# Start-up of the first projection: first weight tile in two halves, low parts of the first two tiles on the vector engine, warm-up matmuls and a new matmul order for the first output

A Trainium2 kernel in raw Bass, reviewed for correctness before it was run.

## The reference

~~~python
import jax, jax.numpy as jnp
from jax import lax
import numpy as np
D_MODEL = 1024
BATCH = 1
SEQ = 512
DEPTH = 2
N_MIXERS = 2
N_POOL_LAYERS = (DEPTH + N_MIXERS - 1) // N_MIXERS
N_MLA_LAYERS = DEPTH // N_MIXERS
EXPAND = 2
POOL_WIDTH = EXPAND * D_MODEL
POOL_WINDOWS = (2, 4, 8, 16)
N_POOL_GROUPS = len(POOL_WINDOWS)
POOL_GROUP = POOL_WIDTH // N_POOL_GROUPS
N_HEADS = 16
QK_NOPE_DIM = 128
QK_ROPE_DIM = 64
QK_HEAD_DIM = QK_NOPE_DIM + QK_ROPE_DIM
V_HEAD_DIM = 128
Q_LORA_RANK = 384
KV_LORA_RANK = 256
MLA_WIDTH = N_HEADS * V_HEAD_DIM
MLA_IN_WIDTH = Q_LORA_RANK + KV_LORA_RANK + QK_ROPE_DIM + MLA_WIDTH
ROPE_THETA = 10000.0
Q_BLOCK = 128
EPS = 1e-6
def rmsnorm(x, g):
    xf = x.astype(jnp.float32)
    inv = lax.rsqrt(jnp.mean(xf * xf, axis=-1, keepdims=True) + EPS)
    return (xf * inv).astype(x.dtype) * g
def causal_window_mean(u, w):
    S = u.shape[1]
    cs = jnp.cumsum(u.astype(jnp.float32), axis=1)
    shifted = jnp.pad(cs, ((0, 0), (w, 0), (0, 0)))[:, :S]
    count = jnp.minimum(jnp.arange(1, S + 1), w).astype(jnp.float32)
    return ((cs - shifted) / count[None, :, None]).astype(u.dtype)
def pool_layer(x, norm_g, w_in, w_group, scale, w_out):
    B, S, _ = x.shape
    h = rmsnorm(x, norm_g)
    uz = h @ w_in
    u, z = uz[..., :POOL_WIDTH], uz[..., POOL_WIDTH:]
    ug = u.reshape(B, S, N_POOL_GROUPS, POOL_GROUP)
    pooled = jnp.stack([causal_window_mean(ug[:, :, g], w)
                        for g, w in enumerate(POOL_WINDOWS)], axis=2) - ug
    mixed = jnp.einsum('bsgc,gcd->bsgd', pooled, w_group).reshape(B, S, POOL_WIDTH) * scale
    y = mixed * jax.nn.silu(z)
    return x + y @ w_out
def rope_tables(positions, dtype):
    inv_freq = 1.0 / (ROPE_THETA ** (jnp.arange(0, QK_ROPE_DIM, 2, dtype=jnp.float32) / QK_ROPE_DIM))
    ang = positions.astype(jnp.float32)[..., None] * inv_freq
    return jnp.cos(ang).astype(dtype), jnp.sin(ang).astype(dtype)
def apply_rope(t, cos, sin):
    half = QK_ROPE_DIM // 2
    t1, t2 = t[..., :half], t[..., half:]
    return jnp.concatenate([t1 * cos - t2 * sin, t2 * cos + t1 * sin], axis=-1)
def causal_mla_attention(q_nope, q_rope, k_nope, k_rope, v):
    B, S, H, _ = q_nope.shape
    nb = S // Q_BLOCK
    scale = QK_HEAD_DIM ** -0.5
    key_pos = jnp.arange(S)
    def to_blocks(t):
        return t.reshape(B, nb, Q_BLOCK, *t.shape[2:]).swapaxes(0, 1)
    def one_block(args):
        qn, qr, start = args
        s = (jnp.einsum('bqhd,bkhd->bhqk', qn, k_nope)
             + jnp.einsum('bqhr,bkr->bhqk', qr, k_rope)).astype(jnp.float32) * scale
        q_pos = start + jnp.arange(Q_BLOCK)
        mask = q_pos[:, None] >= key_pos[None, :]
        s = jnp.where(mask, s, jnp.finfo(jnp.float32).min)
        p = jax.nn.softmax(s, axis=-1).astype(v.dtype)
        return jnp.einsum('bhqk,bkhd->bqhd', p, v)
    starts = jnp.arange(nb, dtype=jnp.int32) * Q_BLOCK
    out = lax.map(one_block, (to_blocks(q_nope), to_blocks(q_rope), starts))
    return out.swapaxes(0, 1).reshape(B, S, H, V_HEAD_DIM)
def mla_layer(x, cos, sin, norm_g, w_in, q_norm_g, w_q_b, kv_norm_g, w_kv_b, w_out):
    B, S, _ = x.shape
    h = rmsnorm(x, norm_g)
    proj = h @ w_in
    o1 = Q_LORA_RANK
    o2 = o1 + KV_LORA_RANK
    o3 = o2 + QK_ROPE_DIM
    q_lat, kv_lat, k_rope, z = proj[..., :o1], proj[..., o1:o2], proj[..., o2:o3], proj[..., o3:]
    q = (rmsnorm(q_lat, q_norm_g) @ w_q_b).reshape(B, S, N_HEADS, QK_HEAD_DIM)
    q_nope, q_rope = q[..., :QK_NOPE_DIM], q[..., QK_NOPE_DIM:]
    kv = (rmsnorm(kv_lat, kv_norm_g) @ w_kv_b).reshape(B, S, N_HEADS, QK_NOPE_DIM + V_HEAD_DIM)
    k_nope, v = kv[..., :QK_NOPE_DIM], kv[..., QK_NOPE_DIM:]
    q_rope = apply_rope(q_rope, cos[:, :, None, :], sin[:, :, None, :])
    k_rope = apply_rope(k_rope, cos, sin)
    o = causal_mla_attention(q_nope, q_rope, k_nope, k_rope, v)
    y = o.reshape(B, S, MLA_WIDTH) * jax.nn.silu(z)
    return x + y @ w_out
def first_inputs(seed: int = 0) -> dict:
    key = jax.random.key(seed)
    ks = jax.random.split(key, 16)
    nrm = jax.random.normal
    Lp, Lm = N_POOL_LAYERS, N_MLA_LAYERS
    x = nrm(ks[0], (BATCH, SEQ, D_MODEL), jnp.float32)
    positions = jnp.broadcast_to(jnp.arange(SEQ, dtype=jnp.int32)[None, :], (BATCH, SEQ))
    return {
        "x": x,
        "positions": positions,
        "pool_norm": 1.0 + 0.02 * nrm(ks[1], (Lp, D_MODEL), jnp.float32),
        "pool_w_in": nrm(ks[2], (Lp, D_MODEL, 2 * POOL_WIDTH), jnp.float32) * D_MODEL ** -0.5,
        "pool_w_group": nrm(ks[3], (Lp, N_POOL_GROUPS, POOL_GROUP, POOL_GROUP), jnp.float32) * POOL_GROUP ** -0.5,
        "pool_scale": 1.0 + 0.02 * nrm(ks[4], (Lp, POOL_WIDTH), jnp.float32),
        "pool_w_out": nrm(ks[5], (Lp, POOL_WIDTH, D_MODEL), jnp.float32) * POOL_WIDTH ** -0.5,
        "mla_norm": 1.0 + 0.02 * nrm(ks[6], (Lm, D_MODEL), jnp.float32),
        "mla_w_in": nrm(ks[7], (Lm, D_MODEL, MLA_IN_WIDTH), jnp.float32) * D_MODEL ** -0.5,
        "mla_q_norm": 1.0 + 0.02 * nrm(ks[8], (Lm, Q_LORA_RANK), jnp.float32),
        "mla_w_q_b": nrm(ks[9], (Lm, Q_LORA_RANK, N_HEADS * QK_HEAD_DIM), jnp.float32) * Q_LORA_RANK ** -0.5,
        "mla_kv_norm": 1.0 + 0.02 * nrm(ks[10], (Lm, KV_LORA_RANK), jnp.float32),
        "mla_w_kv_b": nrm(ks[11], (Lm, KV_LORA_RANK, N_HEADS * (QK_NOPE_DIM + V_HEAD_DIM)), jnp.float32) * KV_LORA_RANK ** -0.5,
        "mla_w_out": nrm(ks[12], (Lm, MLA_WIDTH, D_MODEL), jnp.float32) * MLA_WIDTH ** -0.5,
        "final_norm": 1.0 + 0.02 * nrm(ks[13], (D_MODEL,), jnp.float32),
    }
def first_block(x, positions, pool_norm, pool_w_in, pool_w_group, pool_scale, pool_w_out,
              mla_norm, mla_w_in, mla_q_norm, mla_w_q_b, mla_kv_norm, mla_w_kv_b, mla_w_out,
              final_norm):
    cos, sin = rope_tables(positions, x.dtype)
    for i in range(DEPTH):
        j = i // N_MIXERS
        if i % N_MIXERS == 0:
            x = pool_layer(x, pool_norm[j], pool_w_in[j], pool_w_group[j], pool_scale[j], pool_w_out[j])
        else:
            x = mla_layer(x, cos, sin, mla_norm[j], mla_w_in[j], mla_q_norm[j], mla_w_q_b[j],
                          mla_kv_norm[j], mla_w_kv_b[j], mla_w_out[j])
    return rmsnorm(x, final_norm)
DEPTH_2 = 1
CHUNK = 64
SGU_CHUNK = 128
HEAD_DIM = 64
D_ATTN = D_MODEL // 2
N_ATTN_HEADS = D_ATTN // HEAD_DIM
D_SGU = D_MODEL // 2
SGU_GROUP_DIM = 64
N_SGU_GROUPS = D_SGU // SGU_GROUP_DIM
D_MIX = D_ATTN + D_SGU
D_IN = 3 * D_ATTN + N_ATTN_HEADS + 2 * D_SGU
D_FF = -(-8 * D_MODEL // (3 * 256)) * 256
def rms_norm(x, g):
    xf = x.astype(jnp.float32)
    y = xf * lax.rsqrt(jnp.mean(xf * xf, axis=-1, keepdims=True) + EPS)
    return (y * g.astype(jnp.float32)).astype(x.dtype)
def layer_norm(x, g, b):
    xf = x.astype(jnp.float32)
    mu = jnp.mean(xf, axis=-1, keepdims=True)
    xc = xf - mu
    y = xc * lax.rsqrt(jnp.mean(xc * xc, axis=-1, keepdims=True) + EPS)
    return (y * g.astype(jnp.float32) + b.astype(jnp.float32)).astype(x.dtype)
def forgetting_attention(q, k, v, log_f):
    B, S, H, Dh = q.shape
    nb = S // Q_BLOCK
    c_bhs = jnp.cumsum(log_f, axis=1).transpose(0, 2, 1)
    q_blocks = q.reshape(B, nb, Q_BLOCK, H, Dh).transpose(1, 0, 2, 3, 4)
    cq_blocks = c_bhs.reshape(B, H, nb, Q_BLOCK).transpose(2, 0, 1, 3)
    starts = jnp.arange(nb, dtype=jnp.int32) * Q_BLOCK
    key_pos = jnp.arange(S, dtype=jnp.int32)
    scale = Dh ** -0.5
    def one_block(args):
        qb, cqb, start = args
        s = jnp.einsum('bqhd,bkhd->bhqk', qb, k).astype(jnp.float32) * scale
        s = s + cqb[..., :, None] - c_bhs[..., None, :]
        q_pos = start + jnp.arange(Q_BLOCK, dtype=jnp.int32)
        causal = key_pos[None, :] <= q_pos[:, None]
        s = jnp.where(causal, s, -jnp.inf)
        p = jax.nn.softmax(s, axis=-1).astype(v.dtype)
        return jnp.einsum('bhqk,bkhd->bqhd', p, v)
    out = lax.map(one_block, (q_blocks, cq_blocks, starts))
    return out.transpose(1, 0, 2, 3, 4).reshape(B, S, H * Dh)
def spatial_gating(z, ln_g, ln_b, w_s, b_s):
    B, S, _ = z.shape
    zu, zv = jnp.split(z, 2, axis=-1)
    zv = layer_norm(zv, ln_g, ln_b)
    nc = S // SGU_CHUNK
    zv = zv.reshape(B, nc, SGU_CHUNK, N_SGU_GROUPS, SGU_GROUP_DIM)
    pos = jnp.arange(SGU_CHUNK, dtype=jnp.int32) // CHUNK
    mask = (pos[None, :] <= pos[:, None]).astype(w_s.dtype)
    w = w_s * mask[None]
    mixed = jnp.einsum('gij,bcjgd->bcigd', w, zv) + b_s.T[None, None, :, :, None]
    return zu * mixed.reshape(B, S, D_SGU)
def second_inputs(seed: int = 0) -> dict:
    key = jax.random.key(seed)
    ks = jax.random.split(key, 14)
    f32 = jnp.float32
    nrm = lambda k, shape, s: jax.random.normal(k, shape, f32) * s
    head_bias = jnp.linspace(1.0, 5.0, N_ATTN_HEADS, dtype=f32)
    return {
        'x': jax.random.normal(ks[0], (BATCH, SEQ, D_MODEL), f32),
        'mix_norm_g': 1.0 + nrm(ks[1], (DEPTH_2, D_MODEL), 0.05),
        'w_in': nrm(ks[2], (DEPTH_2, D_MODEL, D_IN), D_MODEL ** -0.5),
        'b_f': head_bias[None, :] + nrm(ks[3], (DEPTH_2, N_ATTN_HEADS), 0.1),
        'sgu_ln_g': 1.0 + nrm(ks[4], (DEPTH_2, D_SGU), 0.05),
        'sgu_ln_b': nrm(ks[5], (DEPTH_2, D_SGU), 0.02),
        'w_s': nrm(ks[6], (DEPTH_2, N_SGU_GROUPS, SGU_CHUNK, SGU_CHUNK), 0.5 * SGU_CHUNK ** -0.5),
        'b_s': 1.0 + nrm(ks[7], (DEPTH_2, N_SGU_GROUPS, SGU_CHUNK), 0.1),
        'out_norm_g': 1.0 + nrm(ks[8], (DEPTH_2, D_MIX), 0.05),
        'w_out': nrm(ks[9], (DEPTH_2, D_MIX, D_MODEL), D_MIX ** -0.5),
        'ffn_norm_g': 1.0 + nrm(ks[10], (DEPTH_2, D_MODEL), 0.05),
        'w_gate_up': nrm(ks[11], (DEPTH_2, D_MODEL, 2 * D_FF), D_MODEL ** -0.5),
        'w_down': nrm(ks[12], (DEPTH_2, D_FF, D_MODEL), D_FF ** -0.5),
        'final_norm_g': 1.0 + nrm(ks[13], (D_MODEL,), 0.05),
    }
def second_block(x, mix_norm_g, w_in, b_f, sgu_ln_g, sgu_ln_b, w_s, b_s, out_norm_g, w_out,
              ffn_norm_g, w_gate_up, w_down, final_norm_g):
    B, S, _ = x.shape
    for l in range(DEPTH_2):
        xn = rms_norm(x, mix_norm_g[l])
        h = xn @ w_in[l]
        q, k, v, f_logit, z = jnp.split(
            h, [D_ATTN, 2 * D_ATTN, 3 * D_ATTN, 3 * D_ATTN + N_ATTN_HEADS], axis=-1)
        q = q.reshape(B, S, N_ATTN_HEADS, HEAD_DIM)
        k = k.reshape(B, S, N_ATTN_HEADS, HEAD_DIM)
        v = v.reshape(B, S, N_ATTN_HEADS, HEAD_DIM)
        log_f = jax.nn.log_sigmoid(f_logit.astype(jnp.float32) + b_f[l].astype(jnp.float32))
        attn = forgetting_attention(q, k, v, log_f)
        sgu = spatial_gating(jax.nn.gelu(z, approximate=False),
                             sgu_ln_g[l], sgu_ln_b[l], w_s[l], b_s[l])
        merged = jnp.concatenate(
            [rms_norm(attn, out_norm_g[l, :D_ATTN]), rms_norm(sgu, out_norm_g[l, D_ATTN:])], axis=-1)
        x = x + merged @ w_out[l]
        xn = rms_norm(x, ffn_norm_g[l])
        gate, up = jnp.split(xn @ w_gate_up[l], 2, axis=-1)
        x = x + (jax.nn.silu(gate) * up) @ w_down[l]
    return rms_norm(x, final_norm_g)
def setup_inputs(seed=0):
    out = dict(first_inputs(seed))
    for name, value in second_inputs(seed + 1).items():
        if name != "x":
            out[name + "_2"] = value
    return out
def reference(
    x, positions, pool_norm, pool_w_in, pool_w_group, pool_scale, pool_w_out, mla_norm,
    mla_w_in, mla_q_norm, mla_w_q_b, mla_kv_norm, mla_w_kv_b, mla_w_out, final_norm,
    mix_norm_g_2, w_in_2, b_f_2, sgu_ln_g_2, sgu_ln_b_2, w_s_2, b_s_2, out_norm_g_2, w_out_2,
    ffn_norm_g_2, w_gate_up_2, w_down_2, final_norm_g_2,
):
    x = first_block(
        x, positions, pool_norm, pool_w_in, pool_w_group, pool_scale, pool_w_out, mla_norm,
        mla_w_in, mla_q_norm, mla_w_q_b, mla_kv_norm, mla_w_kv_b, mla_w_out, final_norm,
    )
    return second_block(
        x, mix_norm_g_2, w_in_2, b_f_2, sgu_ln_g_2, sgu_ln_b_2, w_s_2, b_s_2, out_norm_g_2,
        w_out_2, ffn_norm_g_2, w_gate_up_2, w_down_2, final_norm_g_2,
    )
_drawn_inputs = setup_inputs
def setup_inputs(seed=0):
    import zlib
    import numpy as np
    out = dict(_drawn_inputs(seed))
    spreads = {}
    factors = {'pool_norm': 3.101,
     'pool_scale': 4.881,
     'mla_norm': 8.0,
     'mla_q_norm': 8.0,
     'mla_kv_norm': 8.0,
     'sgu_ln_g_2': 5.489,
     'sgu_ln_b_2': 32.084}
    for name, (base, spread) in spreads.items():
        noise = np.random.default_rng([zlib.crc32(name.encode()), seed]).standard_normal(out[name].shape)
        drawn = base * np.exp(spread * noise) if base else spread * noise
        out[name] = __import__('jax').numpy.asarray(drawn.astype(out[name].dtype))
    for name, factor in factors.items():
        out[name] = (out[name] * factor).astype(out[name].dtype)
    return out
~~~

## The kernel before

This version passed the check below.

Parts that the change does not touch are left out, as marked.

~~~python
from contextlib import ExitStack
import numpy as np
import concourse.bass as bass
from concourse import mybir
P = 128
S = 512
NB = S // P
D = 1024
DC = D // P
POOL_W = 2048
WINDOWS = (2, 4, 8, 16)
PAD = max(WINDOWS)
PC = POOL_W // P
PG = PC // len(WINDOWS)
POOL_ORDER = [PG * (len(WINDOWS) - 1 - n % len(WINDOWS)) + n // len(WINDOWS) for n in range(PC)]
HEADS, NOPE, ROPE, VD = 16, 128, 64, 128
HALF = ROPE // 2
QC, KC = 384 // P, 256 // P
LC = QC + KC
MLA_SCALE = float(NOPE + ROPE) ** -0.5
GH = P // HALF
GROUPS = HEADS // GH
FOX_HEADS, FOX_D = 8, 64
FOX_PAIRS = FOX_HEADS // 2
D_ATTN = FOX_HEADS * FOX_D
SGU_G, SGU_D = 8, 64
D_SGU = SGU_G * SGU_D
AC = D_ATTN // P
SC = D_SGU // P
SGU_HALF = 64
FF = 2816
FC = FF // P
EPS = 1e-6
ZN = PC - 3
MASKED = -1e30
LARGEST = 3e38
ROW = [P * b * (b + 1) // 2 for b in range(NB + 1)]
COLUMN = [sum(S - P * c for c in range(b)) for b in range(NB + 1)]
SCORE_BANK = (0, 0, 1, 2)
SCORE_AT = (0, P, 0, 0)
TWO_PI = 6.283185307179586
TWO_PI_PARTS = (6.28125, 0.0019340515136718750, 1.2556659146e-06)
ROUNDER = 12582912.0
COLUMN_SIZES = (("pool_norm", DC), ("pool_scale", PC), ("mla_norm", DC), ("q_norm", QC), ("kv_norm", KC),
                ("final_norm", DC), ("mix_norm", DC), ("out_norm", DC), ("ffn_norm", DC),
                ("b_s", SGU_G), ("inv_freq", 1), ("rope_sign", 1))
COLUMNS = {name: sum(n for _, n in COLUMN_SIZES[:i]) for i, (name, _) in enumerate(COLUMN_SIZES)}
N_COLUMNS = sum(n for _, n in COLUMN_SIZES)
TILE_SIZES = (("pool_u", PC), ("pool_z", PC), ("pool_group", PC * PG // 8), ("pool_out", PC), ("mla_in", LC + 1 + ZN + 1),
              ("heads", 5 * GROUPS - 1), ("mla_late", PC - ZN), ("mla_out", PC), ("mix", 20),
              ("mix_out", DC), ("ffn_up", 2 * FC), ("ffn_down", FC))
TILE = {name: sum(n for _, n in TILE_SIZES[:i]) for i, (name, _) in enumerate(TILE_SIZES)}
N_TILES = sum(n for _, n in TILE_SIZES)
MIX = (("q", 0), ("k", 0), ("z", 0), ("z", 1), ("v", 0), ("v", 1), ("v", 2), ("v", 3), ("q", 1), ("k", 1),
       ("q", 2), ("k", 2), ("z", 2), ("z", 3), ("q", 3), ("k", 3), ("z", 4), ("z", 5), ("z", 6), ("z", 7))
MIXED = {unit: TILE["mix"] + i for i, unit in enumerate(MIX)}
QUARTER = D_SGU // 2
GATED = QUARTER + FOX_HEADS
WIDE = 4 * GATED
WIDE_TILES = (MIXED["z", 0], MIXED["z", 1])
QK_BANK = (0, 1, 5, 4, 6, 7, 6, 7)
V_BANK = (0, 1, 6, 7)
SGU_BANK = (0, 1, 2, 0)
ATTN_BANK = (6, 7, 3, 4, 1, 2, 0, 5)
SGU_OUT_BANK = (3, 4, 1, 2, 0, 5, 6, 7)
RING = 4
RAW = 2
HALF_D = D // 2
AHEAD = RING - 1
GROUP_TILES = ((("k", 0), ("rope", 0), ("rope", 1)), (("k", 1), ("q", 0), ("q", 1)), (("k", 2), ("q", 2)),
               (("k", 3), ("q", 3)), tuple(("v", b) for b in range(NB)))
UNITS = [(kind, g, j) for g in range(GROUPS) for tile in GROUP_TILES for kind, j in tile]
UNIT = {u: i for i, u in enumerate(UNITS)}
UNIT_BANK = [(4 + i) % 8 for i in range(10)] + [6, 7, 5, 6] + [6 + i % 2 for i in range(14, len(UNITS))]
CHUNKS_OF = {"k": KC, "q": QC, "rope": QC}
ZX_PARTS = ((108, 3), (143, 3), (72, 1), (64, 1))
OUT_BANK = {"pool_out": 4, "mla_out": 7}
ZX_AT = [(i, c) for i, (_, n) in enumerate(ZX_PARTS) for c in range(n)]
# ... lines 79 to 83 left out
EARLY = LC + 1 + ZN - 3
# ... lines 85 to 117 left out
def build(nc, x_in, stream, columns, counts_in, positions, rows_in, w_s, stream_wide, spill, xg_spill, out):
    f32, f32r, i32 = mybir.dt.float32, mybir.dt.float32r, mybir.dt.int32
    ACT = mybir.ActivationFunctionType
    ALU = mybir.AluOpType
    X = mybir.AxisListType.X
    ctx = ExitStack()
    with ctx:
        def sem(name):
            return ctx.enter_context(nc.semaphore(name))
        def sb(name, shape, dtype=f32):
            return ctx.enter_context(nc.sbuf_tensor(name, shape, dtype))
        def place(kib, name, shape, dtype=f32):
            with ExitStack() as s:
                if kib:
                    s.enter_context(nc.sbuf_tensor(f"below_{name}", [P, int(kib * 256)], f32))
                return s.enter_context(nc.sbuf_tensor(name, shape, dtype))
# ... lines 134 to 212 left out
        attn_inv, mixed = place(74, "attn_inv", [P, S]), place(76, "mixed", [P, 2, S])
        ffn_xg_hi, ffn_xg_lo = (place(104 + 16 * i, f"ffn_xg_{i}", [P, DC, S], f32r) for i in range(2))
        ffn_sq, ffn_sqsum = place(136, "ffn_sq", [P, 2, S]), place(140, "ffn_sqsum", [P, S])
        act_hi, act_lo = (place(16 + 44 * i, f"act_{i}", [P, FC, S], f32r) for i in range(2))
        gated, up = place(142, "gated", [P, 2, S]), place(146, "up", [P, 2, S])
        fin_junk, gain_row = place(104, "fin_junk", [P, S]), place(150, "gain_row", [P, D])
        y_out = place(106, "y_out", [P, NB, D])
        fin_sq, fin_inv = place(154, "fin_sq", [P, NB, 2]), place(154.125, "fin_inv", [P, NB])
        bank = [ctx.enter_context(nc.psum_tensor(f"bank{b}", [P, S], f32)) for b in range(8)]
        MEAN_BANK = 7
        def col(name, k=0):
            at = COLUMNS[name] + k
            return cols[:, at:at + 1]
        tile_loaded = [sem(f"tile_loaded_{i}") for i in range(RAW)]
        tile_hi, tile_lo, tile_used = sem("tile_hi"), sem("tile_lo"), sem("tile_used")
        cols_in, small_in, ln_in = sem("cols_in"), sem("small_in"), sem("ln_in")
        patterns, made = sem("patterns"), sem("made")
        x_loaded = [sem(f"x_loaded_{i}") for i in range(4)]
        common = sem("norm_mean"), sem("norm_prepared"), sem("norm_inv"), sem("xg_hi_done"), sem("xg_lo_done")
        norm = {n: NormSemaphores(sem, n, before, DC * i, common)
                for i, (n, before) in enumerate((("pool", 0), ("mla", 1), ("mix", 2), ("ffn", 4)))}
        steps = sem("dve_steps")
        asteps = sem("act_steps")
        in_evac, pooled_ready = sem("in_evac"), sem("pooled_ready")
        pooled_hi_done, pooled_lo_done = sem("pooled_hi_done"), sem("pooled_lo_done")
        z_silu = sem("z_silu")
        half_tile = sem("half_tile")
        y_ready = sem("y_ready")
        y_hi_done, y_lo_done = sem("y_hi_done"), sem("y_lo_done")
        chunk_done = sem("chunk_done")
        pos_in, angle_ready, table_done = sem("pos_in"), sem("angle_ready"), sem("table_done")
# ... lines 244 to 281 left out
        def wait_unit(engine, u):
            if ends_tile(u):
                engine.wait_ge(tile_used, unit_tile(u) + 1)
            else:
                engine.wait_ge(unit_done, sum(not ends_tile(o) for o in UNITS[:UNIT[u] + 1]))
        def by_scalar(u):
            return u[0] == "rope" and u[1] > 0 and u[2] == 1
        def evacuated(u):
            return sum(not by_scalar(o) for o in UNITS[:UNIT[u] + 1])
        def hi_units(u):
            return sum(o[0] != "rope" for o in UNITS[:UNIT[u] + 1])
        def store(engine, i):
            b, half = divmod(i, 2)
            c = slice(HALF_D * half, HALF_D * (half + 1))
            engine.wait_ge(out_ready, i + 1)
            engine.dma_start(out[:, b, c], y_out[:, b, c]).then_inc(stored, 16)
        block = ctx.enter_context(nc.Block())
        @block.sync
        def _(sp):
            sp.dma_start(raw[:, 0, 0:D], stream[0]).then_inc(tile_loaded[0], 16)
            for i in range(4):
                sp.dma_start(x[:, 2 * i:2 * i + 2, :], x_in[:, 2 * i:2 * i + 2, :]).then_inc(x_loaded[i], 16)
            sp.dma_start(raw[:, 1, 0:D], stream[1]).then_inc(tile_loaded[1], 16)
            def load(turn, j):
                if not starts(turn, j, RAW):
                    sp.wait_ge(tile_lo, turn * RING + (j - RAW + 1))
                    if isinstance(turn, int) and j in WIDE_TILES:
                        sp.dma_start(raw[:, j % RAW, :], stream_wide[j - WIDE_TILES[0]]).then_inc(tile_loaded[j % RAW], 16)
                    else:
                        sp.dma_start(raw[:, j % RAW, 0:D], stream[turn * RING + j]).then_inc(tile_loaded[j % RAW], 16)
            def rope_rows(g, part, halves):
                if part == 0:
                    sp.wait_ge(turned_hi_done, 2 * g + 2)
                else:
                    sp.wait_ge(turned_lo_done, 2 * g + 2)
                for i in halves:
                    source, at = (turned_hi, turned_lo)[part], HALF * (2 * part + i)
                    for h in range(GH):
                        sp.dma_start(plain(rope_q[at:at + HALF, g % 2, h, :]),
                                     plain(source[HALF * h:HALF * h + HALF, i, :])).then_inc(rope_q_in, 16)
            def reload(i):
                first, n = ZX_AT.index((i, 0)), ZX_PARTS[i][1]
                sp.dma_start(plain(zx[i][:]), xg_spill[:, first:first + n, :, :]).then_inc(zx_back, 16)
            for turn, j in sweep(sp, TILE["heads"]):
                load(turn, j)
# ... lines 327 to 332 left out
            load(0, TILE["heads"] + 5 * GROUPS + 1)
            sp.wait_ge(mla.scores, 3 * 12)
            sp.wait_ge(zx_spilled, 32)
            sp.wait_ge(rope_q_in, 256 * GROUPS)
            for i in range(3):
                reload(i)
            load(0, TILE["heads"] + 5 * GROUPS + 2)
            sp.wait_ge(tile_used, group_tile(GROUPS - 1, GH) + 1)
            reload(3)
            def stack_head(h):
                pair, rows, slot = h // 2, slice(FOX_D * (h % 2), FOX_D * (h % 2 + 1)), plain(stacked[:, h % 2])
                sp.wait_ge(qk_lo, 2 * pair + 2)
                if h == 0:
                    sp.wait_ge(c_ready, 1)
                    sp.wait_ge(stacked_ones, 1)
                if h >= 2:
                    sp.wait_ge(fox.scores, 3 * (h - 1))
                for at, which, source in ((0, 0, fq_hi), (FOX_D, 0, fq_lo), (0, 1, fq_hi), (0, 2, fk_hi), (FOX_D, 2, fk_hi),
                                          (0, 3, fk_lo)):
                    sp.dma_start(slot[at:at + FOX_D, which, :], plain(source[rows, pair, :])).then_inc(head_stacked[h % 2], 16)
                for at, which, part in ((FOX_D, 1, 0), (FOX_D + 2, 3, 2)):
                    sp.dma_start(slot[at:at + 2, which, :], plain(c_parts[h:h + 1, part:part + 2, :])).then_inc(head_stacked[h % 2], 16)
            for turn, j in sweep(sp, TILE["mix"], first=TILE["heads"] + 5 * GROUPS + 3):
                load(turn, j)
            heads_after = {11: (0, 1), 13: (2, 3), 17: (4, 5), 19: (6,), 21: (7,)}
            for i in range(26):
                load(0, TILE["mix"] + i)
                for h in heads_after.get(i, ()):
                    stack_head(h)
            sp.wait_ge(fox.scores, 3 * FOX_HEADS)
            sp.dma_start(x[:], spill).then_inc(x_back, 16)
            for turn, j in sweep(sp, N_TILES, first=TILE["mix"] + 26):
                load(turn, j)
            for i in (*range(2 * NB - 2), 2 * NB - 1):
                store(sp, i)
            sp.wait_ge(stored, 16 * 2 * NB)
        @block.gpsimd
        def _(pool):
            pool.memset(ident[:], 0.0).then_inc(patterns, 1)
            pool.memset(mask[:], 0.0).then_inc(patterns, 1)
            pool.memset(upper[:], 1.0).then_inc(patterns, 1)
            pool.wait_ge(patterns, 3)
            pool.affine_select(out=ident[:], in_=ident[:], compare_op=ALU.not_equal, fill=1.0, base=0,
                               pattern=[[-1, P]], channel_multiplier=1).then_inc(patterns, 1)
# ... lines 377 to 380 left out
            def low_tiles(n, first=0):
                for turn, j in sweep(pool, n, first=first):
                    pool.wait_ge(tile_hi, turn * RING + (j + 1))
                    width = WIDE if isinstance(turn, int) and j in WIDE_TILES else D
                    pool.tensor_tensor(w_lo[:, j % RING, 0:width], raw[:, j % RAW, 0:width], plain(w_hi[:, j % RING, 0:width]),
                                       ALU.subtract).then_inc(tile_lo, 1)
            def turn_rows(g):
                pool.wait_ge(unit_evac, evacuated(("rope", g, 0)))
                pool.wait_ge(rope_copied, g)
                for i, (t, table, op) in enumerate(((turned_1, sin, ALU.subtract), (turned_2, cos, ALU.add))):
                    pool.tensor_tensor(rope_t[:], rope_2[:], table[:], ALU.mult).then_inc(turn_steps, 1)
                    pool.wait_ge(turn_steps, 2 * g - 1 + i)
                    pool.tensor_tensor(t[:], t[:], rope_t[:], op).then_inc(turned, 1)
                    pool.wait_ge(turned, 2 * g + i + 1)
                for i, t in enumerate((turned_1, turned_2)):
                    pool.wait_ge(turned_hi_done, 2 * g + i + 1)
                    pool.tensor_tensor(turned_lo[:, i, :], t[:], plain(turned_hi[:, i, :]), ALU.subtract).then_inc(turned_lo_done, 1)
            first = 0
            for g in range(1, GROUPS):
                low_tiles(group_tile(g, 0) + AHEAD + 1, first=first)
                first = group_tile(g, 0) + AHEAD + 1
                turn_rows(g)
            low_tiles(TILE["mla_out"] + 1, first=first)
            first = TILE["mla_out"] + 1
            for n, chunks in enumerate((range(0, 4), range(4, 6), range(6, 8), ())):
                if n:
                    low_tiles(first + 1, first=first)
                    first += 1
                for k in chunks:
                    pool.wait_ge(y_hi_done, PC + k + 1)
                    pool.tensor_tensor(y_lo[:, k, :], z[:, k, :], plain(y_hi[:, k, :]), ALU.subtract).then_inc(y_lo_done, 1)
            low_tiles(TILE["mix"], first=first)
            for i in range(22):
                low_tiles(TILE["mix"] + i + 1, first=TILE["mix"] + i)
            for b in range(NB):
                pool.wait_ge(zvn_hi_done, b + 1)
                pool.tensor_tensor(zvn_lo[:, b, :], zv[:, b, :], plain(zvn_hi[:, b, :]), ALU.subtract).then_inc(zvn_lo_done, 1)
            for i in range(22, 24):
                low_tiles(TILE["mix"] + i + 1, first=TILE["mix"] + i)
            low_tiles(N_TILES, first=TILE["mix"] + 24)
        @block.scalar
        def _(act):
            own = [0]
            def settle(instruction):
                own[0] += 1
                instruction.then_inc(asteps, 1)
                act.wait_ge(asteps, own[0])
            def split_tile(stage, turn, j):
                t = TILE[stage] + j + AHEAD
                if isinstance(turn, int) and t >= N_TILES:
                    return
                act.wait_ge(tile_loaded[t % RAW], turn * (16 * RING // RAW) + 16 * (t // RAW + 1))
                if not starts(turn, t, RING):
                    act.wait_ge(tile_used, turn * RING + (t - RING + 1))
                width = WIDE if isinstance(turn, int) and t in WIDE_TILES else D
                act.activation(w_hi[:, t % RING, 0:width], raw[:, t % RAW, 0:width], ACT.Copy).then_inc(tile_hi, 1)
            def norm_in_chunk(n, k, xg, sq, sqsum, gain):
                act.wait_ge(n.x_ready, k + 1)
                act.activation(xg[:, k, :], x[:, k, :], ACT.Copy, scale=gain(k)).then_inc(n.xg_hi, 1)
                if k >= 3:
                    act.wait_ge(n.summed, k - 2)
                act.activation(sq[:, k % 2, :] if k else sqsum[:], x[:, k, :], ACT.Square).then_inc(n.squared, 1)
            def norm_root(n):
                act.wait_ge(n.prepared, n.before + 1)
                act.activation(inv[:], mean_sq[:], ACT.Sqrt).then_inc(n.inv, 1)
            act.dma_start(cols[:], columns).then_inc(cols_in, 16)
            act.dma_start(counts[:], counts_in).then_inc(small_in, 16)
            act.dma_start(b_f[:], rows_in[:, 0:FOX_HEADS]).then_inc(small_in, 16)
            split_tile("pool_u", 0, -3)
            act.wait_ge(cols_in, 16)
            n = norm["pool"]
            for k in range(DC):
                act.wait_ge(x_loaded[k // 2], 16)
                act.activation(pool_xg_hi[:, k, :], x[:, k, :], ACT.Copy, scale=col("pool_norm", k)).then_inc(n.xg_hi, 1)
            split_tile("pool_u", 0, -2)
            for k in range(DC):
                if k >= 3:
                    act.wait_ge(n.summed, k - 2)
                act.activation(pool_sq[:, k % 2, :] if k else pool_sqsum[:], x[:, k, :], ACT.Square).then_inc(n.squared, 1)
                if k == 3:
                    split_tile("pool_u", 0, -1)
            for n in range(PC):
                split_tile("pool_u", 0, n)
                if n == 0:
                    norm_root(norm["pool"])
                else:
                    act.wait_ge(pooled_ready, n)
                    act.activation(pooled_hi[:, POOL_ORDER[n - 1], :], pooled[:, POOL_ORDER[n - 1], :], ACT.Copy).then_inc(pooled_hi_done, 1)
            for n in range(PC):
                split_tile("pool_z", 0, n)
# ... lines 471 to 474 left out
                if n == 0:
                    act.wait_ge(pooled_ready, PC)
                    act.dma_start(pos_i[:], positions).then_inc(pos_in, 16)
                    act.activation(pooled_hi[:, POOL_ORDER[PC - 1], :], pooled[:, POOL_ORDER[PC - 1], :], ACT.Copy).then_inc(pooled_hi_done, 1)
                else:
                    act.wait_ge(in_evac, PC + n)
# ... lines 481 to 483 left out
            def y_high(k, before=0):
                act.wait_ge(mla.out if before else y_ready, k + 1)
                act.activation(y_hi[:, k, :], z[:, k, :], ACT.Copy).then_inc(y_hi_done, 1)
            def out_stage(stage, norm_chunk, first=0):
                for k in range(first, PC):
# ... lines 489 to 500 left out
            def unit_high(u):
# ... lines 502 to 506 left out
                wait_unit(act, u)
                act.activation(target[:, j, :], bank[UNIT_BANK[UNIT[u]]][:], ACT.Copy).then_inc(unit_hi, 1)
            def prepare_tile(g, i):
                for n, (kind, k) in enumerate(GROUP_TILES[i]):
                    if kind != "rope":
                        unit_high((kind, g, k))
                    elif by_scalar((kind, g, k)):
                        wait_unit(act, (kind, g, k))
                        if g > 1:
                            act.wait_ge(turned, 2 * g)
                        act.activation(rope_2[:], bank[UNIT_BANK[UNIT[(kind, g, k)]]][:], ACT.Copy).then_inc(rope_copied, 1)
                    if g and i == 1 and n == 0:
                        turn_split(g)
# ... lines 520 to 526 left out
            def turn_split(g):
# ... lines 528 to 530 left out
                for i, t in enumerate((turned_1, turned_2)):
                    act.activation(turned_hi[:, i, :], t[:], ACT.Copy).then_inc(turned_hi_done, 1)
            act.dma_start(spill, x[:]).then_inc(x_spilled, 16)
            for u in range(LC + 1 + ZN):
# ... lines 535 to 539 left out
                if u == 1:
                    act.wait_ge(norm["mla"].xg_lo, norm["mla"].chunks + DC)
                    for i, part in enumerate((mla_xg_hi, mla_xg_lo)):
                        act.dma_start(xg_spill[:, :, i, :], plain(part[:])).then_inc(zx_spilled, 16)
                if 1 <= u <= LC:
                    act.wait_ge(mla_evac, u)
# ... lines 546 to 741 left out
            def act_high(turn, n):
                index = turn * 2 + n
                act.wait_ge(act_ready, index + 1)
                act.activation(act_hi[:, index, :], up[:, n % 2, :], ACT.Copy).then_inc(act_hi_done, 1)
            for turn, j in sweep(act, 2 * FC):
                split_tile("ffn_up", turn, j)
# ... lines 748 to 757 left out
            act.wait_ge(chunk_done, 1)
            act.activation(fin_junk[:, 0:1], ones[:, 0:1], ACT.Sqrt).then_inc(fin_root, 1)
            act.wait_ge(fin_root, 1)
            def final_root(b):
# ... lines 762 to 778 left out
        def _(dve):
            own = [0]
            def settle(instruction):
                own[0] += 1
                instruction.then_inc(steps, 1)
                dve.wait_ge(steps, own[0])
            def low_chunk(n, k, xg_hi, xg_lo, gain):
                dve.wait_ge(n.xg_hi, n.chunks + k + 1)
                dve.scalar_tensor_tensor(xg_lo[:, k, :], x[:, k, :], gain(k), plain(xg_hi[:, k, :]),
                                         ALU.mult, ALU.subtract).then_inc(n.xg_lo, 1)
            def sum_chunk(n, k, pairs):
                if k:
# ... lines 791 to 793 left out
                    for total, square in pairs:
                        dve.tensor_tensor(total, total, square(k), ALU.add).then_inc(n.summed, 1)
            def norm_chunk(n, k, xg_hi, xg_lo, gain, pairs):
                low_chunk(n, k, xg_hi, xg_lo, gain)
                sum_chunk(n, k, pairs)
# ... lines 799 to 802 left out
            def take_bank(stage, n, k):
                dve.wait_ge(tile_used, TILE[stage] + 2 * (k + 1))
                dve.tensor_tensor(x[:, k, :], bank[(k + OUT_BANK[stage]) % 8][:], x[:, k, :], ALU.add).then_inc(n.x_ready, 1)
            def residual(stage, name, xg_hi, xg_lo, sq, sqsum, gain):
                n = norm[name]
                for k in range(DC + 1):
# ... lines 809 to 812 left out
            def rope_angles(i):
# ... lines 814 to 817 left out
                settle(dve.tensor_scalar(turns_of[:], angle[:], 1.0 / TWO_PI, (0.0, 0.25)[i], ALU.mult, ALU.add))
                settle(dve.tensor_scalar(turns_of[:], turns_of[:], ROUNDER, None, ALU.add))
                settle(dve.tensor_scalar(turns_of[:], turns_of[:], ROUNDER, None, ALU.subtract))
                if i:
                    dve.wait_ge(table_done, 1)
                settle(dve.scalar_tensor_tensor(reduced[:], turns_of[:], -TWO_PI_PARTS[0], angle[:], ALU.mult, ALU.add))
                for part in TWO_PI_PARTS[1:]:
                    settle(dve.scalar_tensor_tensor(reduced[:], turns_of[:], -part, reduced[:], ALU.mult, ALU.add))
                if i:
                    settle(dve.tensor_scalar(reduced[:], reduced[:], TWO_PI / 4, None, ALU.add))
                dve.tensor_scalar(reduced[:], reduced[:], 3.1415925, -3.1415925, ALU.min, ALU.max).then_inc(angle_ready, 1)
            dve.memset(ones[:], 1.0).then_inc(made, 1)
            dve.wait_ge(patterns, 6)
            for i in range(2):
                dve.tensor_tensor(fold[:, ROPE * i:ROPE * (i + 1)], ident[:, 0:ROPE], ident[:, ROPE:P], ALU.add).then_inc(made, 1)
            dve.wait_ge(cols_in, 16)
            n = norm["pool"]
            for k in range(DC):
                low_chunk(n, k, pool_xg_hi, pool_xg_lo, lambda c: col("pool_norm", c))
            for k in range(DC):
                sum_chunk(n, k, [(pool_sqsum[:], lambda c: pool_sq[:, c % 2, :])])
            norm_mean(n, bank[MEAN_BANK])
            dve.wait_ge(small_in, 32)
            dve.tensor_tensor(gain12[:], cols[:, COLUMNS["final_norm"]:COLUMNS["final_norm"] + DC],
                              cols[:, COLUMNS["mix_norm"]:COLUMNS["mix_norm"] + DC], ALU.mult).then_inc(made, 1)
            for i in range(2):
                settle(dve.memset(u_pad[:, i, 0:PAD], 0.0))
            dve.wait_ge(n.inv, n.before + 1)
            def pooled_low(c):
                dve.wait_ge(pooled_hi_done, PC)
                dve.tensor_tensor(pooled_lo[:, c, :], pooled[:, c, :], plain(pooled_hi[:, c, :]),
                                  ALU.subtract).then_inc(pooled_lo_done, 1)
            for c in range(PC):
                window = WINDOWS[POOL_ORDER[c] // PG]
                u = u_pad[:, c % 2, :]
                dve.wait_ge(tile_used, TILE["pool_u"] + c + 1)
                dve.tensor_tensor(u[:, PAD:], bank[c % 4][:], inv[:], ALU.mult).then_inc(in_evac, 1)
                dve.wait_ge(in_evac, c + 1)
# ... lines 856 to 865 left out
                settle(dve.tensor_tensor(other[:, 0:edge], total[:, PAD:PAD + edge], counts[:, 0:edge], ALU.mult))
                dve.tensor_tensor(dst[:, 0:edge], other[:, 0:edge], u[:, PAD:PAD + edge], ALU.subtract).then_inc(pooled_ready, 1)
            for c in range(PC):
                dve.wait_ge(tile_used, TILE["pool_z"] + c + 1)
                dve.tensor_tensor(z[:, c, :], bank[c % 4][:], inv[:], ALU.mult).then_inc(in_evac, 1)
                pooled_low(c)
                if c in (4, 7):
                    rope_angles((c - 4) // 3)
            def y_low(c):
                dve.wait_ge(y_hi_done, c + 1)
                dve.tensor_tensor(y_lo[:, c, :], z[:, c, :], plain(y_hi[:, c, :]), ALU.subtract).then_inc(y_lo_done, 1)
            for c in range(PC):
                if c % 2:
                    dve.wait_ge(tile_used, TILE["pool_group"] + c // 2 + 1)
                else:
                    dve.wait_ge(half_tile, c // 2 + 1)
# ... lines 882 to 890 left out
            def unit_low(u):
                kind, g, j = u
                hi, lo = {"k": (k_hi, k_lo), "q": (q_hi, q_lo), "v": (v_hi, v_lo)}[kind]
                dve.wait_ge(unit_hi, hi_units(u))
                dve.tensor_tensor(lo[:, j, :], bank[UNIT_BANK[UNIT[u]]][:], plain(hi[:, j, :]), ALU.subtract).then_inc(unit_evac, 1)
            def turn_half(g, j):
                u = ("rope", g, j)
# ... lines 898 to 905 left out
                else:
                    settle(dve.tensor_tensor(rope_t[:], source, sin[:], ALU.mult))
                    dve.tensor_tensor(turned_1[:], turned_1[:], rope_t[:], ALU.subtract).then_inc(turned, 1)
                    dve.wait_ge(turned, 2 * g + 1)
                    dve.tensor_tensor(rope_t[:], source, cos[:], ALU.mult).then_inc(unit_evac, 1)
                    dve.wait_ge(unit_evac, evacuated(u))
                    dve.tensor_tensor(turned_2[:], turned_2[:], rope_t[:], ALU.add).then_inc(turned, 1)
            def turned_low(g):
                for i, t in enumerate((turned_1, turned_2)):
                    dve.wait_ge(turned_hi_done, 2 * g + i + 1)
                    dve.tensor_tensor(turned_lo[:, i, :], t[:], plain(turned_hi[:, i, :]), ALU.subtract).then_inc(turned_lo_done, 1)
            def prepare_tile(g, i):
                for kind, k in GROUP_TILES[i]:
# ... lines 919 to 922 left out
            for u in range(LC + 1 + ZN):
                if u == EARLY:
                    prepare_tile(0, 0)
                dve.wait_ge(tile_used, TILE["mla_in"] + u + 1 + int(u >= EARLY))
                source = bank[u % 4][:]
                if u < LC:
# ... lines 929 to 1187 left out
            for c in range(SC):
# ... lines 1189 to 1191 left out
                dve.scalar_tensor_tensor(sgu_lo[:, c, :], bank[6 + c % 2][:], col("out_norm", AC + c), plain(sgu_hi[:, c, :]),
                                         ALU.mult, ALU.subtract).then_inc(sgu_lo_done, 1)
            add_attention(range(5, DC))
            n = norm["ffn"]
# ... lines 1196 to 1205 left out
            def act_low(turn, n):
                index = turn * 2 + n
                dve.wait_ge(act_hi_done, index + 1)
                dve.tensor_tensor(act_lo[:, index, :], up[:, n % 2, :], plain(act_hi[:, index, :]), ALU.subtract).then_inc(act_lo_done, 1)
            for turn, j in sweep(dve, 2 * FC):
                dve.wait_ge(tile_used, turn * RING + (TILE["ffn_up"] + j + 1))
                n = j // 2
                if j % 2 == 0:
# ... lines 1214 to 1242 left out
        def _(pe):
            def three(target, a_hi, a_lo, b_hi, b_lo, start, stop):
                pe.matmul(target, a_hi, b_hi, start=start, stop=False)
                pe.matmul(target, a_hi, b_lo, start=False, stop=False)
                return pe.matmul(target, a_lo, b_hi, start=False, stop=stop)
            def wblock(t, i, width=P):
                return w_hi[:, t % RING, width * i:width * (i + 1)], w_lo[:, t % RING, width * i:width * (i + 1)]
            def wait_tile(turn, t):
                pe.wait_ge(tile_lo, turn * RING + (t + 1))
            def projection(stage, turn, j, b, xg_hi, xg_lo, first=None):
                t = TILE[stage] + j
                wait_tile(turn, t)
                for k in range(DC):
                    if first is not None:
                        pe.wait_ge(first.xg_lo, first.chunks + k + 1)
                    last = three(b[:], *wblock(t, k), xg_hi[:, k, :], xg_lo[:, k, :], k == 0, k == DC - 1)
                last.then_inc(tile_used, 1)
            def mean(sem_in, value, total, b, sem_out):
                pe.wait_ge(sem_in, value)
                pe.matmul(b[:], ones[:], total, start=True, stop=True).then_inc(sem_out, 1)
            def out_tile(stage, j, before, part):
                t = TILE[stage] + j
                wait_tile(0, t)
                for i in part:
                    k = 8 * (j % 2) + i
                    if j < 2 and before and k >= 8:
                        pe.wait_ge(y_last_done, k - 7)
                    elif j < 2:
                        pe.wait_ge(y_lo_done, before + k + 1)
                    last = three(bank[(j // 2 + OUT_BANK[stage]) % 8][:], *wblock(t, i), y_hi[:, k, :], y_lo[:, k, :], k == 0, k == PC - 1)
                if part[-1] == 7:
                    last.then_inc(tile_used, 1)
            def out_product(stage, before, first=0):
                for j in range(first, PC):
                    out_tile(stage, j, before, range(8))
            n = norm["pool"]
            for turn, j in sweep(pe, PC):
                if not starts(turn, j, 4):
                    pe.wait_ge(in_evac, turn * RING + (j - 3))
                projection("pool_u", turn, j, bank[j % 4], pool_xg_hi, pool_xg_lo, n if starts(turn, j, 1) else None)
                if starts(turn, j, 2) and j == 1:
                    pe.wait_ge(made, 1)
                    mean(n.summed, DC - 1, pool_sqsum[:], bank[MEAN_BANK], n.mean)
            for turn, j in sweep(pe, PC):
                pe.wait_ge(in_evac, turn * RING + (PC + j - 3))
                projection("pool_z", turn, j, bank[j % 4], pool_xg_hi, pool_xg_lo)
            for i in range(PC * PG // 8):
                t = TILE["pool_group"] + i
                wait_tile(0, t)
                group = i // 2
                pe.wait_ge(pooled_lo_done, PG * (group + 1))
                for half in range(2):
                    c = 2 * i + half
                    if c < 4:
                        pe.wait_ge(in_evac, 2 * PC - 4 + c + 1)
                    else:
                        pe.wait_ge(y_ready, c - 3)
                    for k in range(PG):
                        last = three(bank[c % 4][:], *wblock(t, PG * half + k), pooled_hi[:, PG * group + k, :],
                                     pooled_lo[:, PG * group + k, :], k == 0, k == PG - 1)
                    last.then_inc(tile_used if half else half_tile, 1)
            out_product("pool_out", 0)
            def unit(u):
# ... lines 1306 to 1322 left out
                else:
                    first, chunks, base = QC if kind == "k" else 0, CHUNKS_OF[kind], unit_place(kind, j)[1]
                    for c in range(chunks):
                        last = three(b[:], *wblock(t, base + c), lat_hi[:, first + c, :], lat_lo[:, first + c, :],
                                     c == 0, c == chunks - 1)
                last.then_inc(tile_used if ends_tile(u) else unit_done, 1)
            def prepare_tile(g, i):
                for kind, k in GROUP_TILES[i]:
                    unit((kind, g, k))
            pe.wait_ge(made, 3)
            n = norm["mla"]
            for u in range(LC + 1 + ZN):
# ... lines 1335 to 1345 left out
                if u == LC + 1:
                    pe.wait_ge(rope_k_ready, 1)
                    pe.matmul(bank[5][:], fold[:], rope_a[:], start=True, stop=True).then_inc(rope_k_summed, 1)
                    for i in range(2):
                        mean(lat_summed, i + 1, lat_sqsum[:, i, :], bank[6 + i], lat_mean)
# ... lines 1351 to 1639 left out
def kernel(x, positions, pool_norm, pool_w_in, pool_w_group, pool_scale, pool_w_out, mla_norm, mla_w_in,
# ... lines 1641 to 1725 left out
    columns = np.concatenate([as_columns(v) for v in (
        pool_norm, pool_scale, mla_norm, mla_q_norm, mla_kv_norm, final_norm, mix_norm, out_norm, ffn_norm,
        b_s, np.tile(inv_freq, GH), sign)], axis=1)
    counts = np.tile((1.0 / np.arange(1, PAD + 1)).astype(np.float32), (P, 1))
    lines = np.tile(np.concatenate([b_f, ln_g, ln_b, final_norm_2]), (P, 1))
    arrays = {
# ... lines 1732 to 1735 left out
        "positions_in": np.tile(positions, (P, 1)),
# ... lines 1737 to 1742 left out
    args = [nc.dram_tensor(k, v.shape, mybir.dt.from_np(v.dtype), kind="ExternalInput").ap() for k, v in arrays.items()]
    spill = nc.dram_tensor("spill", (P, DC, S), mybir.dt.float32, kind="Internal").ap()
    xg_spill = nc.dram_tensor("xg_spill", (P, DC, 2, S), mybir.dt.float32, kind="Internal").ap()
    out = nc.dram_tensor("out", (P, NB, D), mybir.dt.float32, kind="ExternalOutput").ap()
# ... lines 1747 to 1750 left out
~~~

## The change

The change shortens the time before the first useful matmul. The first weight tile arrives, is rounded and is split in two halves, so the tensor engine can start on four chunks while the rest is still loading. The vector engine takes the low parts of the first two tiles from the slower Pool engine. Twelve dummy matmuls on `ones` get the tensor clock up, and `first_tile` runs all products that need only the high part of the activations before those that need the low part.

~~~diff
--- before.py
+++ after.py
@@ -30,8 +30,9 @@
 SGU_HALF = 64
 FF = 2816
 FC = FF // P
 EPS = 1e-6
+WARM = 12
 ZN = PC - 3
 MASKED = -1e30
 LARGEST = 3e38
 ROW = [P * b * (b + 1) // 2 for b in range(NB + 1)]
@@ -224,8 +225,9 @@
             at = COLUMNS[name] + k
             return cols[:, at:at + 1]
         tile_loaded = [sem(f"tile_loaded_{i}") for i in range(RAW)]
         tile_hi, tile_lo, tile_used = sem("tile_hi"), sem("tile_lo"), sem("tile_used")
+        half_loaded, half_hi, half_lo = sem("half_loaded"), sem("half_hi"), sem("half_lo")
         cols_in, small_in, ln_in = sem("cols_in"), sem("small_in"), sem("ln_in")
         patterns, made = sem("patterns"), sem("made")
         x_loaded = [sem(f"x_loaded_{i}") for i in range(4)]
         common = sem("norm_mean"), sem("norm_prepared"), sem("norm_inv"), sem("xg_hi_done"), sem("xg_lo_done")
@@ -297,11 +299,13 @@
             engine.dma_start(out[:, b, c], y_out[:, b, c]).then_inc(stored, 16)
         block = ctx.enter_context(nc.Block())
         @block.sync
         def _(sp):
-            sp.dma_start(raw[:, 0, 0:D], stream[0]).then_inc(tile_loaded[0], 16)
+            sp.dma_start(raw[:, 0, 0:HALF_D], stream[0, :, 0:HALF_D]).then_inc(half_loaded, 16)
             for i in range(4):
                 sp.dma_start(x[:, 2 * i:2 * i + 2, :], x_in[:, 2 * i:2 * i + 2, :]).then_inc(x_loaded[i], 16)
+                if i == 0:
+                    sp.dma_start(raw[:, 0, HALF_D:D], stream[0, :, HALF_D:]).then_inc(tile_loaded[0], 16)
             sp.dma_start(raw[:, 1, 0:D], stream[1]).then_inc(tile_loaded[1], 16)
             def load(turn, j):
                 if not starts(turn, j, RAW):
                     sp.wait_ge(tile_lo, turn * RING + (j - RAW + 1))
@@ -394,9 +398,10 @@
                     pool.wait_ge(turned, 2 * g + i + 1)
                 for i, t in enumerate((turned_1, turned_2)):
                     pool.wait_ge(turned_hi_done, 2 * g + i + 1)
                     pool.tensor_tensor(turned_lo[:, i, :], t[:], plain(turned_hi[:, i, :]), ALU.subtract).then_inc(turned_lo_done, 1)
-            first = 0
+            pool.wait_ge(tile_lo, 2)
+            first = 2
             for g in range(1, GROUPS):
                 low_tiles(group_tile(g, 0) + AHEAD + 1, first=first)
                 first = group_tile(g, 0) + AHEAD + 1
                 turn_rows(g)
@@ -445,12 +450,16 @@
                 act.activation(inv[:], mean_sq[:], ACT.Sqrt).then_inc(n.inv, 1)
             act.dma_start(cols[:], columns).then_inc(cols_in, 16)
             act.dma_start(counts[:], counts_in).then_inc(small_in, 16)
             act.dma_start(b_f[:], rows_in[:, 0:FOX_HEADS]).then_inc(small_in, 16)
-            split_tile("pool_u", 0, -3)
+            act.wait_ge(half_loaded, 16)
+            act.activation(w_hi[:, 0, 0:HALF_D], raw[:, 0, 0:HALF_D], ACT.Copy).then_inc(half_hi, 1)
             act.wait_ge(cols_in, 16)
             n = norm["pool"]
             for k in range(DC):
+                if k == 2:
+                    act.wait_ge(tile_loaded[0], 16)
+                    act.activation(w_hi[:, 0, HALF_D:], raw[:, 0, HALF_D:], ACT.Copy).then_inc(tile_hi, 1)
                 act.wait_ge(x_loaded[k // 2], 16)
                 act.activation(pool_xg_hi[:, k, :], x[:, k, :], ACT.Copy, scale=col("pool_norm", k)).then_inc(n.xg_hi, 1)
             split_tile("pool_u", 0, -2)
             for k in range(DC):
@@ -829,12 +838,19 @@
             dve.memset(ones[:], 1.0).then_inc(made, 1)
             dve.wait_ge(patterns, 6)
             for i in range(2):
                 dve.tensor_tensor(fold[:, ROPE * i:ROPE * (i + 1)], ident[:, 0:ROPE], ident[:, ROPE:P], ALU.add).then_inc(made, 1)
+            dve.wait_ge(half_hi, 1)
+            dve.tensor_tensor(w_lo[:, 0, 0:HALF_D], raw[:, 0, 0:HALF_D], plain(w_hi[:, 0, 0:HALF_D]), ALU.subtract).then_inc(half_lo, 1)
             dve.wait_ge(cols_in, 16)
             n = norm["pool"]
             for k in range(DC):
+                if k == 2:
+                    dve.wait_ge(tile_hi, 1)
+                    dve.tensor_tensor(w_lo[:, 0, HALF_D:], raw[:, 0, HALF_D:], plain(w_hi[:, 0, HALF_D:]), ALU.subtract).then_inc(tile_lo, 1)
                 low_chunk(n, k, pool_xg_hi, pool_xg_lo, lambda c: col("pool_norm", c))
+            dve.wait_ge(tile_hi, 2)
+            dve.tensor_tensor(w_lo[:, 1, :], raw[:, 1, :], plain(w_hi[:, 1, :]), ALU.subtract).then_inc(tile_lo, 1)
             for k in range(DC):
                 sum_chunk(n, k, [(pool_sqsum[:], lambda c: pool_sq[:, c % 2, :])])
             norm_mean(n, bank[MEAN_BANK])
             dve.wait_ge(small_in, 32)
@@ -1274,13 +1290,31 @@
                     last.then_inc(tile_used, 1)
             def out_product(stage, before, first=0):
                 for j in range(first, PC):
                     out_tile(stage, j, before, range(8))
+            pe.wait_ge(made, 1)
+            for i in range(WARM):
+                pe.matmul(bank[7][:, 0:P], ones[:], ones[:], start=True, stop=True)
+            def first_tile(n):
+                for k in range(DC):
+                    if k % 4 == 0:
+                        pe.wait_ge(half_lo if k == 0 else tile_lo, 1)
+                    pe.wait_ge(n.xg_hi, k + 1)
+                    hi, lo = wblock(0, k)
+                    pe.matmul(bank[0][:], hi, pool_xg_hi[:, k, :], start=k == 0, stop=False)
+                    pe.matmul(bank[0][:], lo, pool_xg_hi[:, k, :], start=False, stop=False)
+                for k in range(DC):
+                    pe.wait_ge(n.xg_lo, k + 1)
+                    last = pe.matmul(bank[0][:], wblock(0, k)[0], pool_xg_lo[:, k, :], start=False, stop=k == DC - 1)
+                last.then_inc(tile_used, 1)
             n = norm["pool"]
             for turn, j in sweep(pe, PC):
                 if not starts(turn, j, 4):
                     pe.wait_ge(in_evac, turn * RING + (j - 3))
-                projection("pool_u", turn, j, bank[j % 4], pool_xg_hi, pool_xg_lo, n if starts(turn, j, 1) else None)
+                if starts(turn, j, 1):
+                    first_tile(n)
+                else:
+                    projection("pool_u", turn, j, bank[j % 4], pool_xg_hi, pool_xg_lo)
                 if starts(turn, j, 2) and j == 1:
                     pe.wait_ge(made, 1)
                     mean(n.summed, DC - 1, pool_sqsum[:], bank[MEAN_BANK], n.mean)
             for turn, j in sweep(pe, PC):
~~~

## The check

The check is the build for the chip, then a run in the instruction-level simulator with its race detector on. The run must end, and the outputs must be finite and agree with the reference within bounds. The ways it can end:

A. it passes
B. a data race: two accesses to the same memory (SBUF, PSUM or DRAM) that nothing orders, a PSUM bank conflict among them
C. a semaphore race: a wait that different increments can meet, or an increment or clear that is not ordered with a wait and can change what the wait sees
D. deadlock or hang: instructions wait on each other for ever, whether the build finds the cycle, the simulator stops, or the run times out
E. NaN or inf turns up in an output or on the way
F. wrong values: finite, but they differ from the reference by more than the check allows
G. a read of memory that was never written or still holds another tile's data, or an access out of bounds
H. the build refuses the kernel: no space, an operand or instruction that the hardware rules do not allow, or a check of the builder such as low-precision accumulation
I. the chip stops the program with an error

## The review, before the run

**Widths of the ring buffers (least trusted).** `raw`, `w_hi` and `w_lo` are wider than a normal tile. `WIDE = 4 * GATED = 4 * (256 + 8) = 1056`, while `D = 1024`. The load `raw[:, j % RAW, :], stream_wide[...]` fills a whole row, and every ordinary access is cut to `0:D` or `0:width`.

The new DMAs respect this: `raw[:, 0, 0:HALF_D]` and `raw[:, 0, HALF_D:D]` write columns 0 to 1023. Three new compute instructions do not:
- `act.activation(w_hi[:, 0, HALF_D:], raw[:, 0, HALF_D:], ACT.Copy)` reads columns 512 to 1055.
- `dve.tensor_tensor(w_lo[:, 0, HALF_D:], raw[:, 0, HALF_D:], plain(w_hi[:, 0, HALF_D:]), ...)` reads the same range.
- `dve.tensor_tensor(w_lo[:, 1, :], raw[:, 1, :], plain(w_hi[:, 1, :]), ...)` reads columns 0 to 1055. The slot 1 load and `split_tile` wrote only `0:D` of `raw` and `w_hi`.

Columns 1024 to 1055 of both `raw` slots have no writer until the tiles in `WIDE_TILES`, far later. The first instruction to touch them is the ACT copy at `k == 2`, which reads 32 never-written columns per partition. They hold NaN in the simulator.

No matmul uses those columns before a wide tile rewrites them: `wblock` stops at 1024 for width P. The final output would therefore stay finite. The fault shows only if the run rejects the read or the NaN on the way.

**Semaphore counts.** `tile_loaded[0]` still gets 16 for tile 0, from the second half, so tile 2 still waits for 32. `tile_hi` gets 1 at `k == 2` and 2 from `split_tile("pool_u", 0, -2)`. `tile_lo` gets 1 and 2 from DVE. Pool then starts at `first = 2` behind `pool.wait_ge(tile_lo, 2)`, so the two incrementing engines are ordered. Each half semaphore has one increment and one kind of wait. Safe.

**Deadlock.** ACT emits `xg_hi` 1 and 2, then `tile_hi` 1. DVE consumes those and emits `tile_lo` 1, which frees SP to load tile 2. ACT finishes all eight chunks and tile 1 without waiting for anything that DVE gives, so DVE's wait for `tile_hi` 2 is met. ACT's tile 2 split, inside the square loop, needs `tile_lo` 1 for its load and, through the wait at `k == 3`, `summed` 1, which DVE gives once it has `tile_hi` 2 and `squared` 2, both from earlier ACT instructions. No cycle.

**Reuse of `raw`.** SP overwrites slot 0 after `tile_lo` 1 and slot 1 after 2. ACT's two reads are ordered through `half_hi` and `tile_hi`. DVE's first-half read precedes its second-half subtraction on the same in-order engine. SP does not wait on `half_lo`, so this rests on in-order completion; a small doubt.

**Reuse of `w_hi` and `w_lo`.** Tile 4 overwrites slot 0 only after `tile_used` 1. PE gives that after waiting on `half_lo`, `tile_lo`, `xg_hi` and `xg_lo`. Safe.

**PSUM.** The warm-up matmuls write bank 7 with start and stop set, after `made` reaches 1. Nobody reads that result. The mean matmul on the same engine restarts the bank before DVE reads it. Bank 0 starts at `k == 0`, receives 24 products and stops on the last. Safe.

**Numerics and layout.** `first_tile` sums the same three product families in another order. Chunks 0 to 3 fill exactly 512 columns, so the switch at `k == 4` is right. Operands start at partition 0, and both engines already write f32r outputs of this kind elsewhere. Safe.

**Verdict.** Ordering and counting hold; the open-ended slices do not. The fault is a read of unwritten columns. The main uncertainty is whether the report names the read or the NaN it brings, or ignores padding that never reaches a matmul.

A 12%, B 4%, C 2%, D 2%, E 27%, F 1%, G 49%, H 2%, I 1%.

Forecast: G.

## The result

The version read memory that it had not written, or went out of bounds.

~~~text
RuntimeError: Attempt to read data for sbuf tensor raw (id: 6) accessed memory that's partially uninitialized
~~~

## The repair

A later version passed the same check. Against the failing version:

~~~diff
--- before.py
+++ after.py
@@ -452,19 +452,19 @@
             act.dma_start(counts[:], counts_in).then_inc(small_in, 16)
             act.dma_start(b_f[:], rows_in[:, 0:FOX_HEADS]).then_inc(small_in, 16)
             act.wait_ge(half_loaded, 16)
             act.activation(w_hi[:, 0, 0:HALF_D], raw[:, 0, 0:HALF_D], ACT.Copy).then_inc(half_hi, 1)
             act.wait_ge(cols_in, 16)
             n = norm["pool"]
             for k in range(DC):
                 if k == 2:
                     act.wait_ge(tile_loaded[0], 16)
-                    act.activation(w_hi[:, 0, HALF_D:], raw[:, 0, HALF_D:], ACT.Copy).then_inc(tile_hi, 1)
+                    act.activation(w_hi[:, 0, HALF_D:D], raw[:, 0, HALF_D:D], ACT.Copy).then_inc(tile_hi, 1)
                 act.wait_ge(x_loaded[k // 2], 16)
                 act.activation(pool_xg_hi[:, k, :], x[:, k, :], ACT.Copy, scale=col("pool_norm", k)).then_inc(n.xg_hi, 1)
             split_tile("pool_u", 0, -2)
             for k in range(DC):
                 if k >= 3:
                     act.wait_ge(n.summed, k - 2)
                 act.activation(pool_sq[:, k % 2, :] if k else pool_sqsum[:], x[:, k, :], ACT.Square).then_inc(n.squared, 1)
                 if k == 3:
                     split_tile("pool_u", 0, -1)
@@ -840,22 +840,22 @@
             for i in range(2):
                 dve.tensor_tensor(fold[:, ROPE * i:ROPE * (i + 1)], ident[:, 0:ROPE], ident[:, ROPE:P], ALU.add).then_inc(made, 1)
             dve.wait_ge(half_hi, 1)
             dve.tensor_tensor(w_lo[:, 0, 0:HALF_D], raw[:, 0, 0:HALF_D], plain(w_hi[:, 0, 0:HALF_D]), ALU.subtract).then_inc(half_lo, 1)
             dve.wait_ge(cols_in, 16)
             n = norm["pool"]
             for k in range(DC):
                 if k == 2:
                     dve.wait_ge(tile_hi, 1)
-                    dve.tensor_tensor(w_lo[:, 0, HALF_D:], raw[:, 0, HALF_D:], plain(w_hi[:, 0, HALF_D:]), ALU.subtract).then_inc(tile_lo, 1)
+                    dve.tensor_tensor(w_lo[:, 0, HALF_D:D], raw[:, 0, HALF_D:D], plain(w_hi[:, 0, HALF_D:D]), ALU.subtract).then_inc(tile_lo, 1)
                 low_chunk(n, k, pool_xg_hi, pool_xg_lo, lambda c: col("pool_norm", c))
             dve.wait_ge(tile_hi, 2)
-            dve.tensor_tensor(w_lo[:, 1, :], raw[:, 1, :], plain(w_hi[:, 1, :]), ALU.subtract).then_inc(tile_lo, 1)
+            dve.tensor_tensor(w_lo[:, 1, 0:D], raw[:, 1, 0:D], plain(w_hi[:, 1, 0:D]), ALU.subtract).then_inc(tile_lo, 1)
             for k in range(DC):
                 sum_chunk(n, k, [(pool_sqsum[:], lambda c: pool_sq[:, c % 2, :])])
             norm_mean(n, bank[MEAN_BANK])
             dve.wait_ge(small_in, 32)
             dve.tensor_tensor(gain12[:], cols[:, COLUMNS["final_norm"]:COLUMNS["final_norm"] + DC],
                               cols[:, COLUMNS["mix_norm"]:COLUMNS["mix_norm"] + DC], ALU.mult).then_inc(made, 1)
             for i in range(2):
                 settle(dve.memset(u_pad[:, i, 0:PAD], 0.0))
             dve.wait_ge(n.inv, n.before + 1)
~~~

## Which parts matter

Each of these was run through the same check:

- only the part of the repair at lines 461 to 461 (from `act.activation(w_hi[:, 0, HALF_D:], raw[:, 0, HALF_D:], ACT.Copy).then`) of the failing version: read memory that it had not written, or went out of bounds, as before
- only the part of the repair at lines 849 to 852 (from `dve.tensor_tensor(w_lo[:, 0, HALF_D:], raw[:, 0, HALF_D:], plain(w_hi[`) of the failing version: read memory that it had not written, or went out of bounds, as before

## Why

**The fault.** A row of `raw` is wider than an ordinary weight tile. The constants give `QUARTER = 512 // 2 = 256`, `GATED = 256 + 8 = 264` and `WIDE = 4 * 264 = 1056`, while `D = 1024`. The declaration of `raw` is among the lines left out. The width is inferred from the wide load, which fills `raw[:, j % RAW, :]`, and from the helpers, which cut every tile to `0:width`.

Before the change, tiles 0 and 1 went through `split_tile` and `low_tiles`. Both choose `WIDE` only for tiles in `WIDE_TILES` and `D` otherwise. The change replaces the split of tile 0 and the low parts of both tiles with instructions written by hand (the split of tile 1 still goes through `split_tile`), and three of them have open ends:

- ACT, at `k == 2`: `act.activation(w_hi[:, 0, HALF_D:], raw[:, 0, HALF_D:], ACT.Copy)` reads columns 512 to 1055.
- DVE, at `k == 2`: `dve.tensor_tensor(w_lo[:, 0, HALF_D:], raw[:, 0, HALF_D:], ...)` reads the same columns.
- DVE, after the chunk loop: `dve.tensor_tensor(w_lo[:, 1, :], raw[:, 1, :], ...)` reads columns 0 to 1055.

The loads are bounded. `raw[:, 0, 0:HALF_D]`, `raw[:, 0, HALF_D:D]` and `raw[:, 1, 0:D]` write columns 0 to 1023 only. The printed code writes columns 1024 to 1055 of `raw` only with the tiles in `WIDE_TILES`, which belong to the much later `mix` stage.

**How the message arises.** Of the 544 columns that ACT reads, 512 are written and 32 are not, which matches "partially uninitialized" on `raw`. ACT comes first of the three. Its copy supplies the first `tile_hi` increment. The DVE subtraction at `k == 2` stands behind `dve.wait_ge(tile_hi, 1)`, and the last one behind `dve.wait_ge(tile_hi, 2)`. The message names the tensor but no instruction, so the ACT copy as the first failing read follows from this order.

**The repair.** It ends all three accesses at `D`: `HALF_D:D` twice and `0:D` once, on outputs as well as inputs. Every column of `raw` and `w_hi` that they now read has been written by a DMA or by an ACT copy. That removes the bad read and does not hide it.

The runs of parts show that both places are needed. With only the ACT line cured, the DVE lines still read the tail of `raw`. With only the DVE lines cured, the ACT copy still does. The two DVE lines were tried only together. By the code each of them alone would read 32 unwritten columns (cured singly: not run).

**What has nothing to do with it.** The repair leaves alone the split load, the semaphores `half_loaded`, `half_hi` and `half_lo`, the Pool start at `first = 2`, the `WARM` matmuls and the order inside `first_tile`. The repaired version passes with all of them in place.

**Not settled.** The messages of the two part runs are not printed, so which instruction stopped each of them follows from the code alone.

## On a chip

By the code it would probably do no harm: the 32 extra columns hold leftover bytes, and `wblock` with its default width stops at column 1024, so no printed matmul reads them before a wide tile rewrites `raw`, `w_hi` and `w_lo`. The cost would be 32 needless columns in three instructions. No chip run is shown, and the matmuls on the wide tiles are among the lines left out.

## The review in hindsight

The review was right in letter and cause. The step that decided it was comparing `WIDE = 4 * GATED = 4 * (256 + 8) = 1056` with `D = 1024`, then holding each new slice against the columns that the DMAs write. It listed exactly the three lines that the repair changes. It also put the ACT copy at `k == 2` first, which the `tile_hi` waits support.

Its 27% on E came from doubt over whether the read itself or the NaN it carries would be reported. The tool stopped at the read.

One doubt was not borne out by the check: "SP does not wait on `half_lo`, so this rests on in-order completion; a small doubt". The repair leaves that ordering as it was, and the repaired version passed with the race detector on.

## What to carry to other kernels

When instructions written by hand replace calls to a helper, carry over every bound that the helper applied, above all a width chosen by the kind of tile. In a buffer sized for its widest user, `:` and `start:` reach past what an ordinary load wrote, so compare the columns each slice reads with the columns its producer wrote. Unwritten padding that no matmul consumes can still fail the check when one instruction reads it. Look for every instance: here, curing the ACT line alone or the DVE lines alone still failed.
